# A change to a kernel

A Trainium2 kernel in raw Bass. Each change is traced through the code before it is run; then its result is given, and at the end why.

## The inputs

From the reference program:

~~~python
D_MODEL = 1024
BATCH = 1
SEQ = 1024
DEPTH = 1
CHUNK = 64
D_MIX = D_MODEL
D_A = D_MIX // 2
H_A = 4
C_A = D_A // H_A
MIX_BLOCK = 128
D_B = D_MIX - D_A
HEAD_DIM = 64
H_B = D_B // HEAD_DIM
KV_B = 2
GQA = H_B // KV_B
WINDOW = 128
WIN_CHUNKS = WINDOW // CHUNK
N_BUCKETS = 32
MAX_DISTANCE = 128
IN_WIDTH = 2 * D_A + D_B + 2 * KV_B * HEAD_DIM
D_FF = -(-8 * D_MODEL // (3 * 256)) * 256
EPS = 1e-6
NEG = -1e30
kernel_name = "hybrid_sgu_swa_sink_t5_trunk"
_drawn_inputs = setup_inputs
def setup_inputs(seed: int = 0) -> dict:
    key = jax.random.key(seed)
    ks = jax.random.split(key, 18)
    f32 = jnp.float32
    nrm = lambda k, shape, s: jax.random.normal(k, shape, f32) * s
    return {
        "x": nrm(ks[0], (BATCH, SEQ, D_MODEL), 1.0),
        "mix_norm_g": 1.0 + nrm(ks[1], (DEPTH, D_MODEL), 0.05),
        "w_in": nrm(ks[2], (DEPTH, D_MODEL, IN_WIDTH), D_MODEL ** -0.5),
        "sgu_ln_g": 1.0 + nrm(ks[3], (DEPTH, D_A), 0.05),
        "sgu_ln_b": nrm(ks[4], (DEPTH, D_A), 0.02),
        "sgu_w": nrm(ks[5], (DEPTH, H_A, MIX_BLOCK, MIX_BLOCK), MIX_BLOCK ** -0.5),
        "sgu_b": 1.0 + nrm(ks[6], (DEPTH, H_A, MIX_BLOCK), 0.1),
        "sinks": nrm(ks[7], (DEPTH, H_B), 0.5),
        "rel_bias": nrm(ks[8], (N_BUCKETS, H_B), 0.5),
        "group_norm_g": 1.0 + nrm(ks[9], (DEPTH, D_MIX), 0.05),
        "w_out": nrm(ks[10], (DEPTH, D_MIX, D_MODEL), D_MIX ** -0.5),
        "ffn_norm_g": 1.0 + nrm(ks[11], (DEPTH, D_MODEL), 0.05),
        "w_gate": nrm(ks[12], (DEPTH, D_MODEL, D_FF), D_MODEL ** -0.5),
        "w_up": nrm(ks[13], (DEPTH, D_MODEL, D_FF), D_MODEL ** -0.5),
        "w_down": nrm(ks[14], (DEPTH, D_FF, D_MODEL), D_FF ** -0.5),
        "final_norm_g": 1.0 + nrm(ks[15], (D_MODEL,), 0.05),
    }
def setup_inputs(seed=0):
    import zlib
    import numpy as np
    out = dict(_drawn_inputs(seed))
    spreads = {}
    factors = {'sgu_ln_g': 11.454, 'sgu_ln_b': 27.865, 'sinks': 46.696, 'sgu_b': 3.105}
    for name, (base, spread) in spreads.items():
        noise = np.random.default_rng([zlib.crc32(name.encode()), seed]).standard_normal(out[name].shape)
        drawn = base * np.exp(spread * noise) if base else spread * noise
        out[name] = __import__('jax').numpy.asarray(drawn.astype(out[name].dtype))
    for name, factor in factors.items():
        out[name] = (out[name] * factor).astype(out[name].dtype)
    return out
~~~

## The kernel

This version passes the check below. Parts that the changes do not touch are left out, as marked.

~~~python
import concourse.bass as bass
from concourse import mybir
from contextlib import ExitStack
def bucket_runs(chunk, window, n_buckets, max_distance):
    nb = n_buckets // 2
    exact = nb // 2
    assert max_distance == exact * 2 ** ((nb - exact) // 2)
    def bucket(rel):
        n = abs(rel)
        far = n if n < exact else min(exact + (n * n // (exact * exact)).bit_length() - 1, nb - 1)
        return (nb if rel > 0 else 0) + far
    runs = []
    for at, rel in enumerate(range(1 - window, chunk)):
        if runs and runs[-1][0] == bucket(rel):
            runs[-1][2] = at + 1
# ... lines 16 to 22 stand in the diff
    P = 128
    ROWS, D = x.shape
    T = ROWS // P
    K = D // P
    HA = sgu_wT_in.shape[1]
    DA = HA * P
    NBUCK, HB = rel_bias.shape
# ... lines 30 to 32 left out
    CH = 64
    NCH = ROWS // CH
    WIN = 2 * CH
    KW = CH + P
# ... lines 37 to 41 left out
    C = 512
    HT = T // 2
    assert T == 8 and K == 8 and HA == 4 and G == 4 and D == 2 * C and DA == C
    BASE = -(-(nc.sbuf_usable_end - nc.sbuf_bytes_remaining) // 64) * 64
    def at(name, kb, shape, dtype=F32):
        n = 4
        for s in shape[1:]:
            n *= s
        offset = BASE + int(kb * 1024)
        assert offset + n <= nc.sbuf_usable_end, name
        return nc.alloc_sbuf_tensor_at(name, shape, dtype, offset=offset)
# ... lines 53 to 58 left out
    by_offset = at("by_offset", 120, [CH, HB, KW])
    rel_rep = at("rel_rep", 126, [CH, NBUCK, HB])
    w_hi = [at(f"w_hi{s}", 128 + 8 * s, [P, K, P], F32R) for s in range(2)]
    w_lo = [at(f"w_lo{s}", 132 + 8 * s, [P, K, P], F32R) for s in range(2)]
# ... lines 63 to 78 stand in the diff
    D_raw = {n: at(f"{n}_raw", a[1], [P, 4, C]) for n, a in D_AT.items()}
    D_lo = {n: at(f"{n}_lo", a[2], [P, 4, C], F32R) for n, a in D_AT.items()}
    xb = at("xb", 168, [P, 4, C])
# ... lines 82 to 94 left out
    qT = [at("qT0", 168, [P, NCH // 2, G, CH]), at("qT1", 176, [P, NCH // 2, G, CH])]
# ... lines 96 to 98 left out
    S = at("S", 16, [P, KV, 2, 2, WIN])
# ... lines 100 to 103 left out
    ya = at("ya", 96, [P, T, 2, HA, P], F32R)
    woA_hi, woA_lo = at("woA_hi", 64, [P, HA, D], F32R), at("woA_lo", 80, [P, HA, D], F32R)
# ... lines 106 to 120 left out
    COMBO_HI.update(B11=B11[:, :, 0], B21=B21[:, :, 0])
    COMBO_LO.update(B11=B11[:, :, 1], B21=B21[:, :, 1])
# ... lines 123 to 148 left out
    def cols(n):
        c0[0] += n
        assert c0[0] <= 256
# ... lines 152 to 158 stand in the diff
    sinks_rep, neg_sink = cols(HB), cols(HB)
    smax, neg_m, sink_d, den, sink_e, den_all, rden = (cols(HB) for _ in range(7))
    minus_half, mix_g = cols(T), cols(K)
    late = at("late", 207, [P, 64])
    ssq2, ms2, rstd2 = late[:, 0:T], late[:, T:2 * T], late[:, 2 * T:3 * T]
# ... lines 164 to 170 stand in the diff
    xt = x.rearrange("(t p) d -> t p d", p=P)
    assert tuple(xT.shape) == (2, K, P, C) and tuple(mix_gT.shape) == (P, K)
    ot = out.rearrange("(t p) d -> t p d", p=P)
    w_in_k = w_in.rearrange("(k p) n -> p k n", p=P)
# ... lines 175 to 187 left out
    D_SCALED, D_SPLITS = {"D2": 0, "D1": 4, "D3": 8, "D4": 16}, ("D2", "D1", "D3", "D4")
# ... lines 189 to 195 left out
    YA_TOTALS = ((V[:, 2], 4), (roots[1], 6))
# ... lines 197 to 227 left out
    DOWN_BANK.update(P6=DOWN_BANK["P1"], P7=DOWN_BANK["P1"], P4=DOWN_BANK["P1"], P5=DOWN_BANK["P2"], P3=DOWN_BANK["P2"])
# ... lines 229 to 244 left out
    ROOT_BANK, MIX_BANK = 2, (3, 4)
    STORES = [[slice(0, D)]] * (T - 1) + [[slice(0, C), slice(C, D)]]
    with ExitStack() as ctx:
        ps = ctx.enter_context(nc.psum_tensor("ps", [P, 8, C], F32))
        def sem(name):
            return ctx.enter_context(nc.semaphore(name))
        ident_set, ident_ready, consts_ready, zero_ready = (sem(n) for n in ("ident_set", "ident_ready", "consts_ready", "zero_ready"))
        wv0_in, rel_in, setup_in, ffng_in, fin_in = (
            sem(n) for n in ("wv0_in", "rel_in", "setup_in", "ffng_in", "fin_in"))
        bias_out, bias_in, rel_built = sem("bias_out"), sem("bias_in"), sem("rel_built")
        wT_ready, rowsum_done, Bc_ready, sinks_ready = (sem(n) for n in ("wT_ready", "rowsum_done", "Bc_ready", "sinks_ready"))
        x_in = [sem(f"x_in{s}") for s in range(4)]
        x_sq, x_mse, x_rstd, rstd_T, root_rows_ready, roots_out, roots_in, hT0_hi_ready, hT_hi_ready, hT_ready = (
            sem(n) for n in ("x_sq", "x_mse", "x_rstd", "rstd_T", "root_rows_ready", "roots_out", "roots_in", "hT0_hi_ready", "hT_hi_ready", "hT_ready"))
# ... lines 259 to 261 left out
        va_done, v_ready, v_bn, v_stats, v_mse, v_rstd, vn_ready = (
            sem(n) for n in ("va_done", "v_ready", "v_bn", "v_stats", "v_mse", "v_rstd", "vn_ready"))
# ... lines 264 to 284 left out
        T2_raw, T4_raw, combo_raw, combo_hi, combo_ready = (sem(n) for n in ("T2_raw", "T4_raw", "combo_raw", "combo_hi", "combo_ready"))
# ... lines 286 to 297 left out
        def _(sp):
# ... lines 299 to 302 left out
            def xT_load(h, k):
                if h:
                    sp.wait_ge(hT_hi_ready, max(k, 1))
                sp.dma_start(hT_raw[h][:, k, :], xT[h, k]).then_inc(block_in[k], 16)
# ... lines 307 to 321 left out
            sp.dma_start(rel_rep[:].rearrange("p b h -> p (b h)"),
                         rel_bias.rearrange("b h -> (b h)").partition_broadcast(CH)).then_inc(rel_in, 16)
            sp.dma_start(gains, gainsT).then_inc(setup_in, 16)
            sp.dma_start(sgu_wT[:], sgu_wT_in).then_inc(setup_in, 16)
            sp.dma_start(sinks_rep, sinks.partition_broadcast(P)).then_inc(setup_in, 16)
            sp.dma_start(bsB[:].rearrange("p h n -> p (h n)"), sgu_b.rearrange("h n -> (h n)").partition_broadcast(P)).then_inc(setup_in, 16)
            for r in range(4):
                xT_load(1, 2 * r)
                x_load(r)
                xT_load(1, 2 * r + 1)
            item_load(0)
# ... lines 333 to 338 stand in the diff
            for i in range(4):
                in_block(wA_raw[i], i, 0, 0, slot_in[i])
            sp.wait_ge(bias_out, 16)
            for i in range(4):
                in_block(s2[i], i, 0, 0, slot_in[i])
            sp.wait_ge(va_done, T)
            for k in range(4):
                sp.dma_start(D_raw["D1"][:, k, :], xT[0, k]).then_inc(block_in[k], 16)
# ... lines 347 to 353 stand in the diff
            sp.wait_ge(vn_ready, T)
            sp.wait_ge(w_split, 2)
            for i in range(4):
# ... lines 357 to 361 left out
            for k in range(4):
                sp.wait_ge(w_summed, k + 1)
                sp.dma_start(D_raw["D3"][:, k, :], xT[0, 4 + k]).then_inc(block_in[k], 16)
                sp.dma_start(stg_x[k][:], xT[0, k]).then_inc(block_in[k], 16)
            sp.wait_ge(prod_done, in_at("P1", 3))
            for k in range(4):
                sp.dma_start(D_raw["D4"][:, k, :], xT[1, 4 + k]).then_inc(block_in[4 + k], 16)
# ... lines 369 to 382 left out
            sp.wait_ge(ya_mixed, 2 * HA)
            sp.dma_start(ffn_gB[:], ffn_norm_g.partition_broadcast(P)).then_inc(ffng_in, 16)
# ... lines 385 to 388 left out
            sp.dma_start(V2_pairs[CH:P, :, 0], V2_pairs[0:CH, :, 1]).then_inc(vshift_in, 16)
            sp.dma_start(V2_pairs[0:CH, 1:, 0], V2_pairs[CH:P, :NCH // 2 - 1, 1]).then_inc(vshift_in, 16)
# ... lines 391 to 542 left out
            for s in range(NSLOT, NSTEP):
# ... lines 544 to 549 left out
                if s == NSLOT + 2 * T:
                    sp.dma_start(fin_g[:], final_norm_g.partition_broadcast(P)).then_inc(fin_in, 16)
# ... lines 552 to 559 left out
        def _(pool):
            nc.gpsimd.memset(ident[:], 0.0).then_inc(ident_set, 1)
            nc.gpsimd.memset(minus_half, -0.5).then_inc(consts_ready, 1)
            pool.wait_ge(ident_set, 1)
            nc.gpsimd.affine_select(out=ident[:], in_=ident[:], compare_op=ALU.not_equal, fill=1.0, base=0,
                                    pattern=[[-1, P]], channel_multiplier=1).then_inc(ident_ready, 1)
            def root(src, ms, dst, n, mse, done, value):
                nc.gpsimd.tensor_scalar(ms, src, 1.0 / n, EPS, ALU.mult, ALU.add).then_inc(mse, 1)
                pool.wait_ge(mse, value)
                nc.gpsimd.tensor_tensor(dst, ms, minus_half[:, 0:dst.shape[1]], ALU.pow).then_inc(done, 1)
            def x_roots(h):
                cs = slice(HT * h, HT * h + HT)
                pool.wait_ge(x_sq, HT * h + HT)
                root(ssq_x[:, cs], ms_x[:, cs], rstd_x[:, cs], D, x_mse, x_rstd, h + 1)
            def v_root(r):
                pool.wait_ge(v_stats, r + 1)
                nc.gpsimd.tensor_scalar(ms_v[:, r:r + 1], mv_v[:, 2 * r + 1:2 * r + 2], EPS, None, ALU.add).then_inc(v_mse, 1)
# ... lines 577 to 583 stand in the diff
            runs = bucket_runs(CH, WIN, NBUCK, 128)
            for n, (b, lo, hi) in enumerate(runs):
                last = nc.gpsimd.tensor_copy(by_offset[:, :, lo:hi],
                                             rel_rep[:, b, :].unsqueeze(2).to_broadcast([CH, HB, hi - lo]))
# ... lines 588 to 597 left out
            for k in range(4):
                pool.wait_ge(block_in[k], LOADED[k] + 48)
                combine(D_raw["D1"][:, k], D_raw["D1"][:, k], xb[:, k], ALU.subtract).then_inc(d_summed, 1)
            for k in range(4):
                pool.wait_ge(d_scaled, D_SCALED["D1"] + k + 1)
                combine(D_raw["D2"][:, k], D_raw["D2"][:, k], D_raw["D1"][:, k], ALU.subtract).then_inc(d_summed, 1)
            for i in range(4):
                pool.wait_ge(slot_in[8 + i], 2 * BLOCK[i])
                combine(s1[i][:], s1[i][:], stg[i][:], ALU.add).then_inc(w_summed, 1)
            for i in range(4):
                pool.wait_ge(slot_in[i], 2 * BLOCK[i])
                pool.wait_ge(w_summed, i + 1)
                combine(s2[i][:], s1[i][:], s2[i][:], ALU.subtract).then_inc(w_summed, 1)
            for k in range(4):
                pool.wait_ge(d_scaled, D_SCALED["D3"] + 2 * k + 2)
                combine(D_raw["D3"][:, k], D_raw["D3"][:, k], stg_x[k][:], ALU.subtract).then_inc(d_summed, 1)
            for k in range(4):
                pool.wait_ge(d_scaled, D_SCALED["D4"] + k + 1)
                combine(D_raw["D4"][:, k], D_raw["D4"][:, k], D_raw["D2"][:, k], ALU.subtract).then_inc(d_summed, 1)
            def gate(g):
                h, half = GATES[g]
                if g == 0:
                    pool.wait_ge(ya_mixed, 2 * HA)
                pool.wait_ge(u_ready, g + 1)
                slot = vn[:, h, HT * half:HT * half + HT].rearrange("p t n -> p (t n)")
                combine(slot, slot, GATE_U[g], ALU.mult).then_inc(ya_gated, 1)
            def ya_sum(n):
# ... lines 625 to 628 left out
                combine(V[:, dst], V[:, dst], V[:, src], ALU.add).then_inc(ya_summed, 1)
# ... lines 630 to 633 left out
            for i in range(4):
                pool.wait_ge(slot_in[8 + i], 3 * BLOCK[i])
                combine(s1[i][:], s1[i][:], s2[i][:], ALU.subtract).then_inc(w_summed, 1)
                if i % 2:
                    gate(i // 2)
            for i in range(4):
                pool.wait_ge(slot_in[i], 4 * BLOCK[i])
                combine(wA_raw[i][:], stg[i][:], wA_raw[i][:], ALU.subtract).then_inc(w_summed, 1)
# ... lines 642 to 645 left out
            nc.gpsimd.memset(V2_pairs[0:CH, 0, 0], 0.0).then_inc(zero_ready, 1)
# ... lines 647 to 652 left out
            def w_sum(i, n, m):
                sub = nc.gpsimd.tensor_tensor
                if n == "S1":
# ... lines 656 to 658 left out
                    sub(w_r["P5", m][:], A21s[m][:], A22s[m][:], ALU.add).then_inc(w_summed, 1)
                elif n == "S2":
# ... lines 661 to 666 left out
                    sub(w_r["P6", m][:], w_r["P5", m][:], (w_r["P1", m] if i else A11x[m])[:], ALU.subtract).then_inc(w_summed, 1)
                elif n == "S3":
                    if i:
                        pool.wait_ge(prod_done, done_at(i - 1, "P7", m))
                    sub(w_r["P7", m][:], (w_r["P1", m] if i else A11x[m])[:], A21s[m][:], ALU.subtract).then_inc(w_summed, 1)
                else:
# ... lines 673 to 676 left out
                    sub(w_r["P3", m][:], w_r["P2", m][:], w_r["P6", m][:], ALU.subtract).then_inc(w_summed, 1)
            def yb_sums(r):
                pool.wait_ge(yb_squared, r + 1)
                nc.gpsimd.tensor_tensor(yb_sq[:, 0:2], yb_sq[:, 0:2], yb_sq[:, 2:4], ALU.add).then_inc(yb_halved, 1)
# ... lines 681 to 683 left out
                nc.gpsimd.tensor_tensor(yb_sum4[:], yb_sq[:, 0], yb_sq[:, 1], ALU.add).then_inc(yb_summed, 1)
# ... lines 685 to 705 left out
            def wd_sums(q):
                n = 4 * q
                pool.wait_ge(wd_in, 32 * (q + 1))
                for d, x, y in ((1, 1, 0), (3, 3, 1), (2, 2, 3), (0, 3, 0)):
                    nc.gpsimd.tensor_tensor(wd[:, d, :], wd[:, x, :], wd[:, y, :], ALU.subtract).then_inc(wd_summed, 1)
                    n += 1
                    pool.wait_ge(wd_summed, n)
            def a_sums(i):
# ... lines 714 to 716 left out
                nc.gpsimd.tensor_tensor(Q1[:], U2[:], U5[:], ALU.add).then_inc(a_summed, 1)
# ... lines 718 to 720 left out
                nc.gpsimd.tensor_tensor(Q2[:], Q1[:], U1[i % 2][:], ALU.subtract).then_inc(a_summed, 1)
                nc.gpsimd.tensor_tensor(U2[:], U1[i % 2][:], U2[:], ALU.subtract).then_inc(a_summed, 1)
# ... lines 723 to 726 left out
                nc.gpsimd.tensor_tensor(Q4[:], U4[:], Q2[:], ALU.subtract).then_inc(a_summed, 1)
# ... lines 728 to 749 left out
            nc.gpsimd.tensor_scalar(ms_h, ssq_h, 1.0 / D, EPS, ALU.mult, ALU.add).then_inc(half_mse, 1)
            pool.wait_ge(half_mse, 1)
            for r in range(HT, T - 1):
                pool.wait_ge(ssq_ready, r + 1)
                nc.gpsimd.tensor_scalar(ms_f[:, r:r + 1], ssq_f[:, r:r + 1], 1.0 / D, ms_h[:, r - HT:r - HT + 1], ALU.mult, ALU.add).then_inc(fin_mse, 1)
# ... lines 755 to 759 left out
        def _(pe):
            mm = nc.tensor.matmul
# ... lines 762 to 775 left out
            for n in range(WARM):
                nc.tensor.transpose(ps[:, 0, 0:P], ident[:], ident[:])
            for k in range(2):
# ... lines 779 to 783 left out
                for t in range(HT):
                    mm(ps[:, t, :], hT_hi[0][:, k, t * P:(t + 1) * P], wv_hi[:, k], start=k == 0, stop=False)
                pe.wait_ge(wv_split, k + 1)
                for t in range(HT):
                    mm(ps[:, t, :], hT_hi[0][:, k, t * P:(t + 1) * P], wv_lo[:, k], start=False, stop=False)
                pe.wait_ge(hT_ready, k + 1)
                for t in range(HT):
                    mm(ps[:, t, :], hT_lo[0][:, k, t * P:(t + 1) * P], wv_hi[:, k], start=False, stop=False)
            for k in range(2, K):
# ... lines 793 to 807 stand in the diff
                if j >= 2:
                    pe.wait_ge(c_out, j - 1)
                s = ITEMS.index(c)
# ... lines 811 to 814 left out
            IN_ROWS.update({p: (D_hi[n][:], D_lo[n][:]) for p, n in (("P6", "D2"), ("P5", "D1"), ("P7", "D3"), ("P4", "D4"))})
            def in_product(p, i):
                pe.wait_ge(w_split, in_split_at(p, i))
                if p == "P1":
                    if i < 2:
                        pe.wait_ge(c_out, 3 + i)
                    elif i == 2:
                        pe.wait_ge(root_rows_ready, 1)
                    else:
                        pe.wait_ge(v_ready, T)
                elif p == "P2":
                    if i < 2:
                        pe.wait_ge(v_ready, T)
# ... lines 828 to 855 left out
            def spatial(m):
# ... lines 857 to 860 left out
                else:
                    pe.wait_ge(Bc_ready, 1)
# ... lines 863 to 875 left out
            def value_windows(w):
                pe.wait_ge(ya_mixed, 2 * HA)
# ... lines 878 to 892 left out
            def logits(r):
# ... lines 894 to 900 left out
                for ci in range(2):
                    c = 2 * r + ci
                    for tp in range(2):
                        for g in range(KV):
                            rows = slice(g * DH, (g + 1) * DH)
                            q = qT[r // HT][rows, c % (NCH // 2), 2 * tp:2 * tp + 2, :].rearrange("p t q -> p (t q)")
                            last = mm(ps[:, 3 + g, (2 * ci + tp) * P:(2 * ci + tp + 1) * P], q, kT[rows, c * CH:c * CH + WIN],
                                      start=True, stop=True)
                last.then_inc(logits_done, 1)
            def probs_T(r, ci):
# ... lines 911 to 915 left out
                for g in range(KV):
                    for tp in range(2):
                        last = nc.tensor.transpose(ps[:, 5, (2 * g + tp) * P:(2 * g + tp + 1) * P], S[:, g, ci, tp, :], ident[:])
                last.then_inc(p_T, 1)
            def values(r):
                pe.wait_ge(pT_ready, 2 * r + 2)
                if r:
# ... lines 923 to 929 stand in the diff
                        last = mm(ps[g * DH:(g + 1) * DH, 6, ci * G * CH:(ci + 1) * G * CH], V2[:, 2 * r + ci, g, :], pT[:, ci, g * G * CH:(g + 1) * G * CH],
                                  start=True, stop=True)
                last.then_inc(pv_done, 1)
            def yb_rows(r):
                if r < T - 1:
                    pe.wait_ge(yb_summed, r + 1)
                    nc.tensor.transpose(ps[:, 6, 0:P], yb_sum4[:], ident[:]).then_inc(yb_T, 1)
                    return
                pe.wait_ge(ybraw_ready, r + 1)
                for t in range(G):
                    last = nc.tensor.transpose(ps[:, 6, t * P:(t + 1) * P], yb_raw[:, t, :], ident[:])
# ... lines 941 to 955 left out
            def out_unit(r, n):
# ... lines 957 to 962 left out
                if n < 2:
                    if u == 0:
                        pe.wait_ge(wo_split, HA)
# ... lines 966 to 974 left out
                for k in range(4):
                    if n == 2 and r == 0:
                        pe.wait_ge(wo_split, HA + k + 1)
# ... lines 978 to 1103 left out
        def _(act_e):
            actv = nc.scalar.activation
            def square(r):
                act_e.wait_ge(x_in[r % 4], 16 * (r // 4 + 1))
                actv(xs[r % 4][:], xs[r % 4][:], ACT.Square, accum_out=ssq_x[:, r:r + 1]).then_inc(x_sq, 1)
            def xT_block(h, k):
                act_e.wait_ge(block_in[k], LOADED[k] + 16 * h)
                actv(hT_hi[h][:, k, :], hT_raw[h][:, k, :], ACT.Copy, scale=mix_g[:, k:k + 1]).then_inc(hT_hi_ready, 1)
            def wv_block(k):
# ... lines 1113 to 1116 left out
                actv(wv_hi[:, k, :], wv_raw[k // 2][:, k % 2, :], ACT.Copy).then_inc(wv_hi_ready, 1)
            def gated_rows(r):
# ... lines 1119 to 1122 left out
                actv(v_sb[r % 4][:], ps[:, r, :], ACT.Gelu_apprx_tanh, scale=rstd_x[:, r:r + 1]).then_inc(v_ready, 1)
            def item(c):
                n = ITEMS.index(c)
                act_e.wait_ge(raw_in[n], 16)
                actv(w_hi[n][:].rearrange("p k n -> p (k n)"), raw[n][:], ACT.Copy).then_inc(w_hi_ready, 1)
            act_e.dma_start(mix_g, mix_gT).then_inc(wv0_in, 16)
# ... lines 1129 to 1141 left out
            item("v")
            square(6)
            square(7)
# ... lines 1145 to 1155 stand in the diff
                if p == "P1":
                    act_e.wait_ge(slot_in[i], 2 * BLOCK[i])
                elif p == "P2":
# ... lines 1159 to 1175 left out
                actv(hi[:], src[:], ACT.Copy).then_inc(w_hi_ready, 1)
            def d_scale(n, k):
                if n == "D1":
                    act_e.wait_ge(d_summed, k + 1)
                else:
                    act_e.wait_ge(block_in[k if n == "D3" else 4 + k], LOADED[k if n == "D3" else 4 + k] + {"D2": 32, "D3": 80, "D4": 48}[n])
                g = k if n == "D1" else 4 + k
                actv(D_raw[n][:, k], D_raw[n][:, k], ACT.Copy, scale=mix_g[:, g:g + 1]).then_inc(d_scaled, 1)
                if n == "D3":
                    actv(stg_x[k][:], stg_x[k][:], ACT.Copy, scale=mix_g[:, k:k + 1]).then_inc(d_scaled, 1)
            def d_to_hi(n, k):
                if n == "D1":
                    act_e.wait_ge(d_scaled, D_SCALED["D1"] + k + 1)
                else:
                    act_e.wait_ge(d_summed, 4 + k + 1 if n == "D2" else 8 + k + 1 if n == "D3" else 12 + k + 1)
                actv(D_hi[n][:, k], D_raw[n][:, k], ACT.Copy).then_inc(combo_hi, 1)
            def product_copy(p, i):
# ... lines 1193 to 1196 left out
                actv(dst[:, i], ps[:, in_bank(p, i), :], ACT.Copy).then_inc(copied, 1)
# ... lines 1198 to 1203 left out
            def ya_hi_rows(g):
# ... lines 1205 to 1210 left out
                actv(ya[:, HT * half:HT * half + HT, 0, h, :], ya_slot(g), ACT.Copy).then_inc(ya_hi_ready, 1)
# ... lines 1212 to 1218 left out
            def value_copy(w):
                act_e.wait_ge(vwin_T, w + 1)
                actv(V2_pairs[:, 4 * w:4 * w + 4, 1], ps[:, 3 + w, :].rearrange("p (c n) -> p c n", n=P), ACT.Copy).then_inc(vwin_ready, 1)
# ... lines 1222 to 1228 stand in the diff
            for i in range(4):
                in_weight_hi("P1", i)
            for k in range(4):
                d_scale("D2", k)
            for k in range(4):
                d_scale("D1", k)
            for k in range(4):
                d_to_hi("D2", k)
# ... lines 1237 to 1305 left out
            def probs_to_sbuf(r, ci):
# ... lines 1307 to 1309 left out
                actv(pT[:, ci, :], ps[:, 5, :], ACT.Copy).then_inc(pT_ready, 1)
            def yb_to_sbuf(r):
# ... lines 1312 to 1314 left out
                actv(yb_raw[:].rearrange("p t (c q) -> p t c q", c=2), ps[:, 6, :].rearrange("p (c t q) -> p t c q", c=2, t=G),
                     ACT.Copy).then_inc(ybraw_ready, 1)
# ... lines 1317 to 1319 left out
                actv(yb[r % 2][:, 0], yb_raw[:], ACT.Copy).then_inc(yb_hi_ready, 1)
# ... lines 1321 to 1331 left out
            def woB_piece(t):
# ... lines 1333 to 1340 left out
                actv(woB_hi[:, t, :], woB_raw[tile][:], ACT.Copy, scale=grp_g[:, HA + t:HA + t + 1]).then_inc(wo_hi_ready, 1)
# ... lines 1342 to 1346 left out
            def h2_split(r, kh):
# ... lines 1348 to 1350 left out
                if r == 0:
                    act_e.wait_ge(*((ya_ready, 2 * HA) if kh else (wo_split, 2 * HA)))
                if r < HT:
                    actv((B11, B21)[kh][:, r, 0].rearrange(flat), src, ACT.Copy)
                    actv(T14_raw[:, r, kh].rearrange(flat), src, ACT.Copy).then_inc(combo_raw, 1)
# ... lines 1356 to 1444 left out
            def copy_product(i, n):
# ... lines 1446 to 1480 left out
                actv(dst[:], ps[:, bank(i, p, m), :], ACT.Copy).then_inc(copied, 1)
# ... lines 1482 to 1490 left out
            def step_to_hi(s):
                n = s % NSLOT
                act_e.wait_ge(slot_in[n], IN_SLOT[n] + 32 * (s // NSLOT + 1))
                actv(ra_hi[n][:], ra[n][:], ACT.Copy).then_inc(step_hi, 1)
                actv(rb_hi[n][:], rb[n][:], ACT.Copy).then_inc(step_hi, 1)
# ... lines 1496 to 1578 left out
            actv(Y[:, T - 1, C:D], Y[:, T - 1, C:D], ACT.Copy, scale=rstd_f[:, T - 1:T]).then_inc(fin_ready, 1)
        @block.vector
        def _(dve):
            tt, ts, stt = nc.vector.tensor_tensor, nc.vector.tensor_scalar, nc.vector.scalar_tensor_tensor
            copy = nc.vector.tensor_copy
            def xT_lo(h, k):
# ... lines 1585 to 1588 left out
                stt(hT_lo[h][:, k, :], hT_raw[h][:, k, :], mix_g[:, k:k + 1], hT_hi[h][:, k, :].bitcast(F32), ALU.mult, ALU.subtract).then_inc(hT_ready, 1)
            def wv_block(k):
                dve.wait_ge(wv_hi_ready, k + 1)
                tt(wv_lo[:, k, :], wv_raw[k // 2][:, k % 2, :], wv_hi[:, k, :].bitcast(F32), ALU.subtract).then_inc(wv_split, 1)
            def v_normal(r):
                dve.wait_ge(v_ready, r + 1)
# ... lines 1595 to 1599 left out
            def v_centre(r):
                dve.wait_ge(v_rstd, r + 1)
                ts(vn[:, :, r, :], v_sb[r % 4][:].rearrange("p (h n) -> p h n", h=HA), mv_v[:, 2 * r:2 * r + 1], rstd_v[:, r:r + 1], ALU.subtract, ALU.mult).then_inc(vn_ready, 1)
            def item(c):
                n = ITEMS.index(c)
                dve.wait_ge(w_hi_ready, n + 1)
                tt(w_lo[n][:].rearrange("p k n -> p (k n)"), raw[n][:], w_hi[n][:].rearrange("p k n -> p (k n)").bitcast(F32), ALU.subtract).then_inc(w_split, 1)
            def woA_piece(m):
                dve.wait_ge(wo_hi_ready, m + 1)
# ... lines 1609 to 1626 stand in the diff
                        rows = slice(t2 * CH, (t2 + 1) * CH)
                        last = ts(neg_sink[rows].rearrange("p (g c a) -> p g c a", g=KV, c=2)[:, :, ci, :],
                                  sinks_rep[rows].rearrange("p (g a b) -> p g a b", g=KV, a=2)[:, :, :, t2], -1.0, None, ALU.mult)
                last.then_inc(sinks_ready, 1)
            dve.wait_ge(wv0_in, 32)
            dve.wait_ge(block_in[0], LOADED[0])
            ts(hT_hi[0][:, 0, :], hT_raw[0][:, 0, :], mix_g[:, 0:1], None, ALU.mult).then_inc(hT0_hi_ready, 1)
            for k in range(K):
# ... lines 1635 to 1641 stand in the diff
                v_normal(r)
                if r:
                    v_centre(r - 1)
# ... lines 1645 to 1651 stand in the diff
                    v_centre(r - 1)
            v_centre(T - 1)
# ... lines 1654 to 1663 stand in the diff
                hi, lo = (wA_hi[i], wA_lo[i]) if p in ("P1", "P6", "P7") else (wB_hi[i], (s2_lo if p == "P4" else wB_lo)[i])
                src = {"P1": wA_raw, "P2": wB_raw, "P6": s2, "P5": s1, "P7": wA_raw, "P3": s1, "P4": s2}[p][i]
                tt(lo[:], src[:], hi[:].bitcast(F32), ALU.subtract).then_inc(w_split, 1)
            def d_to_lo(n, k):
# ... lines 1668 to 1673 stand in the diff
                dve.wait_ge(mix_done, m + 1)
                if m == 0:
                    dve.wait_ge(Bc_ready, 1)
                stt(vn[:, h, HT * half:HT * half + HT], ps[:, MIX_BANK[m % 2], :].rearrange("p (t n) -> p t n", n=P), ln_g[:, h:h + 1],
                    Bc[:, h, :].unsqueeze(1).to_broadcast([P, HT, P]), ALU.mult, ALU.add).then_inc(ya_mixed, 1)
            def product_add(p, i):
# ... lines 1680 to 1684 left out
                tt(dst[:, i], ps[:, in_bank(p, i), :], dst[:, i], ALU.add).then_inc(c_summed, 1)
            def corner(p, i):
# ... lines 1687 to 1693 left out
                if i < 2:
# ... lines 1695 to 1699 left out
                    stt(qT[half][:, :, 2 * i + f, :], src.rearrange(chunks, q=CH), SCALE, roots[half][:].rearrange(chunks, q=CH), ALU.mult, ALU.mult).then_inc(c_out, 1)
                else:
                    tt(GATE_U[2 * CORNERS.index(p) + i - 2], src, roots[half][:], ALU.mult).then_inc(c_out, 1)
            def ya_lo_rows(g):
# ... lines 1704 to 1706 left out
                tt(ya[:, rows, 1, h, :], vn[:, h, rows], ya[:, rows, 0, h, :].bitcast(F32), ALU.subtract).then_inc(ya_ready, 1)
            def ya_sum(n):
# ... lines 1709 to 1711 left out
                tt(roots[1][:] if n == 5 else V[:, dst], V[:, dst], V[:, src], ALU.add).then_inc(ya_summed, 1)
            def ya_total_sums(half):
                dve.wait_ge(ya_total, half + 1)
                nc.vector.tensor_reduce(ssqA[:, HT * half:HT * half + HT], ps[:, 7, :].rearrange("p (t n) -> p t n", n=P), AX.X, ALU.add).then_inc(ssqA_ready, 1)
            evict(0)
# ... lines 1717 to 1722 stand in the diff
            evict(3)
            d_to_lo("D2", 2)
            d_to_lo("D2", 3)
# ... lines 1726 to 1809 left out
            def maxima(r):
                nc.vector.tensor_reduce(smax, S[:].rearrange("p g c a j -> p (g c a) j"), AX.X, ALU.max).then_inc(s_max, 1)
                dve.wait_ge(s_max, r + 1)
                stt(neg_m, smax, -1.0, neg_sink, ALU.mult, ALU.min).then_inc(negm_ready, 1)
                dve.wait_ge(negm_ready, r + 1)
                tt(sink_d, neg_m, neg_sink, ALU.subtract).then_inc(sinkd_ready, 1)
            def normal_probs(r):
                dve.wait_ge(p_ready, r + 1)
                dve.wait_ge(sinke_ready, r + 1)
                tt(den_all, den, sink_e, ALU.add).then_inc(den_ready, 1)
# ... lines 1820 to 1823 left out
                tt(flat, flat, rden.unsqueeze(2).to_broadcast([P, HB, WIN]), ALU.mult).then_inc(pn_ready, 1)
            def yb_lo(r):
                dve.wait_ge(yb_hi_ready, r + 1)
                tt(yb[r % 2][:, 1], yb_raw[:], yb[r % 2][:, 0].bitcast(F32), ALU.subtract).then_inc(yb_ready, 1)
            def yb_totals(r):
                dve.wait_ge(yb_T, r + 1)
                nc.vector.tensor_reduce(ssqB[:, r:r + 1], ps[:, 6, 0:P], AX.X, ALU.add).then_inc(yb_totalled, 1)
            def woB_piece(t):
                dve.wait_ge(wo_hi_ready, HA + t + 1)
                if t == 2:
                    dve.wait_ge(ya_summed, 6)
                stt(woB_lo[:, t, :], woB_raw[IN_ORDER["P4"][t]][:], grp_g[:, HA + t:HA + t + 1], woB_hi[:, t, :].bitcast(F32), ALU.mult, ALU.subtract).then_inc(wo_split, 1)
            def add_out(r, n):
# ... lines 1837 to 1847 left out
                stt(xr[r % 3][:, cs], ps[:, u % 3, :], scale, xr[r % 3][:, cs], ALU.mult, ALU.add).then_inc(out_added, 1)
# ... lines 1849 to 1984 left out
            def sum_product(i, n):
# ... lines 1986 to 1990 left out
                tt(dst[:], ps[:, bank(i, p, m), :], dst[:], ALU.add).then_inc(c_summed, 1)
            def gate(i, n):
                dve.wait_ge(silu_done, 4 * i + n + 1)
                if n < 3:
                    u = (U1[i % 2], U5, U2)[n]
                    dve.wait_ge(c_summed, IN_ADDS + 6 * i + 2 * n + 2)
                    tt(u[:], (G1, G5, G2)[n][:], u[:], ALU.mult).then_inc(a_ready, 1)
                else:
# ... lines 1999 to 2004 left out
                    tt(U4[:], ps[:, bank(i, "P4", 1), :], G5[:], ALU.mult).then_inc(a_ready, 1)
            def step_to_lo(s):
# ... lines 2007 to 2010 left out
                tt(rb_lo[n][:], rb[n][:], rb_hi[n][:].bitcast(F32), ALU.subtract).then_inc(step_split, 1)
# ... lines 2012 to 2075 left out
            def add_product(q, n):
# ... lines 2077 to 2089 left out
                tt(Y[:, r0 + n, cs], ps[:, DOWN_BANK[p][n], :], Y[:, r0 + n, cs], ALU.add).then_inc(y_added, 1)
            def final(r):
                dve.wait_ge(fin_rstd, r + 1)
                for cs in STORES[r][:1]:
                    stt(Y[:, r, cs], Y[:, r, cs], rstd_f[:, r:r + 1], fin_g[:, cs], ALU.mult, ALU.mult).then_inc(fin_ready, 1)
# ... lines 2095 to 2104 left out
            for n in range(HT):
                add_product(len(PR) - 1, n)
                if n == HT - 1:
                    dve.wait_ge(y_added, HT * len(PR) + 1)
                    dve.wait_ge(half_mse, 1)
                    dve.wait_ge(fin_mse, T - 1)
                    nc.vector.tensor_tensor_reduce(junk[:, C:D], Y[:, T - 1, 0:C], Y[:, T - 1, 0:C], 1.0 / D, ms_h[:, HT - 1:HT], ALU.mult, ALU.add, ms_f[:, T - 1:T]).then_inc(fin_mse, 1)
                final(HT + n)
# ... lines 2113 to 2119 stand in the diff
    import concourse.bacc as _bacc
    from concourse import mybir as _mybir
    from concourse.bass_utils import run_bass_kernel_spmd as _run
    nc = _bacc.Bacc("TRN2", target_bir_lowering=False, num_devices=1)
    arrays, args = {}, []
    x, g = _np.asarray(inputs["x"]), _np.asarray(inputs["mix_norm_g"])
    laid = {"xT": x.reshape(2, x.shape[1] // 2, -1, 128).transpose(0, 2, 3, 1), "mix_gT": g.reshape(-1, 128).T}
    laid["sgu_wT"] = _np.asarray(inputs["sgu_w"])[0].transpose(2, 0, 1)
# ... lines 2128 to 2130 left out
    laid["gainsT"] = _np.concatenate(columns, axis=1)
    for name in _INS:
        a = _np.ascontiguousarray(laid[name] if name in laid else inputs[name])
        if name not in laid and name not in ("rel_bias", "final_norm_g"):
            a = a.reshape(a.shape[1:])
        arrays[f"in_{name}"] = a
        args.append(nc.dram_tensor(f"in_{name}", a.shape, _mybir.dt.from_np(a.dtype), kind="ExternalInput").ap())
    shape = arrays["in_x"].shape
    out = nc.dram_tensor("out_0", shape, _mybir.dt.float32, kind="ExternalOutput").ap()
    hybrid_trunk_layer(nc, *args, out)
    r = _run(nc, [arrays], core_ids=[0])
    return r.results[0]["out_0"].reshape((1,) + shape)
~~~

## The check

Each version is built for the chip and then run in the instruction-level simulator with its race detector on. The run must end, and the outputs must be finite and agree with the reference within bounds. A version can fail by a data race, a semaphore race, a deadlock, NaN or inf, wrong values, a read of memory that it has not written, or a refusal by the build. The simulator fills memory that was never written with NaN and refuses most reads of bytes that still belong to an earlier tile.

## Change 1, to the kernel above

~~~diff
--- before.py
+++ after.py
@@ -16,7 +16,7 @@
         else:
             runs.append([bucket(rel), at, at + 1])
     return runs
-def hybrid_trunk_layer(nc, x, xT, mix_gT, w_in, sgu_wT_in, gainsT, sgu_b, sinks, rel_bias,
+def hybrid_trunk_layer(nc, x, xT, mix_gT, w_in, sgu_w, sgu_wT_in, gainsT, sgu_b, sinks, rel_bias,
                        w_out, ffn_norm_g, w_gate, w_up, w_down, final_norm_g, out):
     F32, F32R = mybir.dt.float32, mybir.dt.float32r
     ALU, ACT, AX = mybir.AluOpType, mybir.ActivationFunctionType, mybir.AxisListType
@@ -63,16 +63,14 @@
     wv_raw = [at(f"wv_raw{j}", 144 + 4 * j, [P, 2, C]) for j in range(4)]
     raw = [at(f"raw{s}", 160 + 4 * s, [P, D]) for s in range(2)]
     vn = at("vn", 144, [P, HA, T, P])
-    bsB = at("bsB", 188, [P, HA, P])
-    roots_all, root_rows = at("roots", 184, [P, 2, C]), at("root_rows", 206, [T, P])
+    bsB, sgu_rows = at("bsB", 182, [P, HA, P]), at("sgu_rows", 188, [P, HA, P])
+    roots_all, root_rows = at("roots", 184, [P, 2, C]), at("root_rows", 206, [T + HA, P])
     roots = [roots_all[:, h] for h in range(2)]
     kT, vT = at("kT", 192, [P, CH + ROWS]), at("vT", 196.25, [P, CH + ROWS])
     ident = at("ident", 200.5, [P, P])
     small = at("small", 201, [P, 256])
     sgu_wT, Bc = at("sgu_wT", 202, [P, HA, P]), at("Bc", 204, [P, HA, P])
     NV = K + 2 * HA
-    ones = at("ones", 206.5, [P, P], F32R)
-    sgu_hi, sgu_lo = at("sgu_hi", 176, [P, HA, P], F32R), at("sgu_lo", 178, [P, HA, P], F32R)
     PR = ("P1", "P2", "P6", "P5", "P7", "P3", "P4")
     D_AT = {"D2": (64, 72, 176), "D1": (80, 88, 88), "D3": (0, 16, 16), "D4": (32, 48, 48)}
     D_hi = {n: at(f"{n}_hi", a[0], [P, 4, C], F32R) for n, a in D_AT.items()}
@@ -152,7 +150,8 @@
         return small[:, c0[0] - n:c0[0]]
     gains = cols(NV)
     grp_g, ln_g, ln_b = gains[:, 0:K], gains[:, K:K + HA], gains[:, K + HA:NV]
-    ssq_x, ms_x, rstd_x = cols(T), cols(T), cols(T)
+    ssq_x, ms_x, root_cols = cols(T), cols(T), cols(T + HA)
+    rstd_x, sgu_sums = root_cols[:, 0:T], root_cols[:, T:T + HA]
     st_v, mv_v, ms_v, rstd_v = cols(6), cols(2 * T), cols(T), cols(T)
     ssqA, msA, rA = cols(T), cols(T), cols(T)
     ssqB, msB, rB = cols(T), cols(T), cols(T)
@@ -164,7 +163,7 @@
     ssq_f, ms_f, rstd_f = late[:, 3 * T:4 * T], late[:, 4 * T:5 * T], late[:, 5 * T:6 * T]
     ssq_h, ms_h = late[:, 6 * T:6 * T + HT], late[:, 6 * T + HT:7 * T]
     bias_dram = nc.dram_tensor("bias_by_offset", [CH, HB, KW], F32, kind="Internal")
-    root_dram = nc.dram_tensor("row_roots", [T, P], F32, kind="Internal")
+    root_dram = nc.dram_tensor("row_roots", [T + HA, P], F32, kind="Internal")
     x2_dram = nc.dram_tensor("x2_rows", [T, P, D], F32, kind="Internal")
     a_dram = {n: nc.dram_tensor(f"act_{n}", [IT, P, C], F32, kind="Internal") for n in ("A11", "A12", "A22", "S1", "S2", "S3", "S4")}
     wT_dram = nc.dram_tensor("w_down_T", [IT, 4, P, C], F32, kind="Internal")
@@ -333,6 +332,7 @@
             x_load(4)
             x_load(5)
             item_load(1)
+            sp.dma_start(sgu_rows[:], sgu_w.rearrange("h p q -> p h q")).then_inc(setup_in, 16)
             x_load(6)
             x_load(7)
             sp.wait_ge(x_sq, T)
@@ -347,7 +347,7 @@
                 sp.dma_start(xb[:, k, :], xT[1, k]).then_inc(block_in[k], 16)
             for k in range(4):
                 sp.dma_start(D_raw["D2"][:, k, :], xT[0, 4 + k]).then_inc(block_in[4 + k], 16)
-            sp.wait_ge(Bc_ready, 1)
+            sp.wait_ge(rowsum_done, 1)
             for t2 in range(2):
                 skew = bass.AP(tensor=bias_dram, offset=CH - 1 + t2 * KW, ap=[[HB * KW - 1, CH], [2 * KW, HB // 2], [1, WIN]])
                 sp.dma_start(bias[t2 * CH:(t2 + 1) * CH].rearrange("p g a j -> p (g a) j"), skew).then_inc(bias_in, 16)
@@ -577,7 +577,6 @@
                 pool.wait_ge(v_mse, r + 1)
                 nc.gpsimd.tensor_tensor(rstd_v[:, r:r + 1], ms_v[:, r:r + 1], minus_half[:, 0:1], ALU.pow).then_inc(v_rstd, 1)
             pool.wait_ge(consts_ready, 1)
-            nc.gpsimd.memset(ones[:].bitcast(F32), 1.0).then_inc(zero_ready, 1)
             nc.gpsimd.memset(kT[:, 0:CH], 0.0).then_inc(zero_ready, 1)
             nc.gpsimd.memset(vT[:, 0:CH], 0.0).then_inc(zero_ready, 1)
             pool.wait_ge(rel_in, 16)
@@ -793,15 +792,11 @@
                 gate_block(0, k)
             for k in range(K):
                 gate_block(1, k)
-                if k == 4:
-                    pe.wait_ge(wT_ready, 3)
-                    pe.wait_ge(zero_ready, 3)
-                    pe.wait_ge(v_ready, HT)
-                    mm(ps[:, 3, :], ones[:], sgu_hi[:].rearrange("q h p -> q (h p)"), start=True, stop=False)
-                    mm(ps[:, 3, :], ones[:], sgu_lo[:].rearrange("q h p -> q (h p)"), start=False, stop=True).then_inc(rowsum_done, 1)
                 if k == 5:
                     pe.wait_ge(x_rstd, 2)
-                    nc.tensor.transpose(ps[0:T, ROOT_BANK, 0:P], rstd_x, ident[:]).then_inc(rstd_T, 1)
+                    pe.wait_ge(rowsum_done, 1)
+                    pe.wait_ge(v_ready, HT)
+                    nc.tensor.transpose(ps[0:T + HA, ROOT_BANK, 0:P], root_cols, ident[:]).then_inc(rstd_T, 1)
             def unit(j):
                 c, half = UNITS[j]
                 pe.wait_ge(w_split, ITEMS.index(c) + 1)
@@ -923,7 +918,7 @@
                     pe.wait_ge(yb_totalled, r)
                 else:
                     pe.wait_ge(c_summed, added_at("P3", 3))
-                    pe.wait_ge(zero_ready, 4)
+                    pe.wait_ge(zero_ready, 3)
                     pe.wait_ge(vshift_in, 32)
                 for ci in range(2):
                     for g in range(KV):
@@ -1145,11 +1140,12 @@
             act_e.wait_ge(rel_built, 1)
             act_e.dma_start(bias_dram.ap()[:, :, 0:CH + WIN - 1], by_offset[:, :, 0:CH + WIN - 1]).then_inc(bias_out, 16)
             act_e.wait_ge(rstd_T, 1)
-            actv(root_rows[:], ps[0:T, ROOT_BANK, 0:P], ACT.Copy).then_inc(root_rows_ready, 1)
+            actv(root_rows[:], ps[0:T + HA, ROOT_BANK, 0:P], ACT.Copy).then_inc(root_rows_ready, 1)
             act_e.wait_ge(root_rows_ready, 1)
             act_e.dma_start(root_dram.ap(), root_rows[:]).then_inc(roots_out, 16)
             act_e.wait_ge(roots_out, 16)
-            act_e.dma_start(roots_all[:].rearrange("p h n -> p (h n)"), root_dram.ap().rearrange("t p -> (t p)").partition_broadcast(P)).then_inc(roots_in, 16)
+            act_e.dma_start(roots_all[:].rearrange("p h n -> p (h n)"), root_dram.ap()[0:T].rearrange("t p -> (t p)").partition_broadcast(P)).then_inc(roots_in, 16)
+            act_e.dma_start(Bc[:].rearrange("p h n -> p (h n)"), root_dram.ap()[T:T + HA].rearrange("t p -> (t p)").partition_broadcast(P)).then_inc(roots_in, 16)
             for r in range(HT, T):
                 gated_rows(r)
             def in_weight_hi(p, i):
@@ -1222,7 +1218,7 @@
             def woA_piece(m):
                 act_e.wait_ge(raw_in[m % 2], 32 + 16 * (m // 2))
                 if m == 0:
-                    act_e.wait_ge(setup_in, 64)
+                    act_e.wait_ge(setup_in, 80)
                     act_e.wait_ge(prod_done, in_at("P6", 3))
                     act_e.wait_ge(d_summed, 16)
                 actv(woA_hi[:, m, :], raw[m % 2][:], ACT.Copy, scale=grp_g[:, m:m + 1]).then_inc(wo_hi_ready, 1)
@@ -1609,18 +1605,17 @@
                 if m == 0:
                     dve.wait_ge(prod_done, in_at("P5", 3))
                 stt(woA_lo[:, m, :], raw[m % 2][:], grp_g[:, m:m + 1], woA_hi[:, m, :].bitcast(F32), ALU.mult, ALU.subtract).then_inc(wo_split, 1)
-            def setup_copies():
-                dve.wait_ge(setup_in, 64)
+            def row_sums():
+                dve.wait_ge(setup_in, 80)
                 nc.vector.memset(sgu_wT[CH:P, :, 0:CH], 0.0).then_inc(wT_ready, 1)
-                dve.wait_ge(wT_ready, 1)
-                copy(sgu_hi[:], sgu_wT[:]).then_inc(wT_ready, 1)
+                nc.vector.memset(sgu_rows[0:CH, :, CH:P], 0.0).then_inc(wT_ready, 1)
                 dve.wait_ge(wT_ready, 2)
-                tt(sgu_lo[:], sgu_wT[:], sgu_hi[:].bitcast(F32), ALU.subtract).then_inc(wT_ready, 1)
+                nc.vector.tensor_reduce(sgu_sums, sgu_rows[:], AX.X, ALU.add).then_inc(rowsum_done, 1)
             def offsets():
-                dve.wait_ge(rowsum_done, 1)
-                dve.wait_ge(setup_in, 64)
+                dve.wait_ge(roots_in, 32)
+                dve.wait_ge(setup_in, 80)
                 for h in range(HA):
-                    last = stt(Bc[:, h, :], ps[:, 3, h * P:(h + 1) * P], ln_b[:, h:h + 1], bsB[:, h, :], ALU.mult, ALU.add)
+                    last = stt(Bc[:, h, :], Bc[:, h, :], ln_b[:, h:h + 1], bsB[:, h, :], ALU.mult, ALU.add)
                 last.then_inc(Bc_ready, 1)
                 for ci in range(2):
                     for t2 in range(2):
@@ -1635,7 +1630,6 @@
                 wv_block(k)
                 xT_lo(0, k)
             xT_lo(1, 0)
-            setup_copies()
             for k in range(1, K):
                 xT_lo(1, k)
             for r in range(HT):
@@ -1645,7 +1639,7 @@
             v_centre(HT - 1)
             item("k")
             item("v")
-            offsets()
+            row_sums()
             for r in range(HT, T):
                 v_normal(r)
                 if r > HT:
@@ -1654,10 +1648,10 @@
             def evict(j):
                 c, half = UNITS[j]
                 dve.wait_ge(prod_done, j + 1)
-                dve.wait_ge(roots_in, 16)
+                dve.wait_ge(roots_in, 32)
                 rows = slice(CH + half * C, CH + (half + 1) * C)
                 if j == 0:
-                    dve.wait_ge(zero_ready, 3)
+                    dve.wait_ge(zero_ready, 2)
                 tt((kT if c == "k" else vT)[:, rows], ps[:, j % 2, :], roots[half][:], ALU.mult).then_inc(c_out, 1)
             def in_weight_lo(p, i):
                 dve.wait_ge(w_hi_ready, in_split_at(p, i))
@@ -1668,6 +1662,8 @@
                 dve.wait_ge(combo_hi, 4 * D_SPLITS.index(n) + k + 1)
                 if n == "D1":
                     dve.wait_ge(d_summed, 4 + k + 1)
+                if n == "D2" and k == 3:
+                    dve.wait_ge(Bc_ready, 1)
                 tt(D_lo[n][:, k], D_raw[n][:, k], D_hi[n][:, k].bitcast(F32), ALU.subtract).then_inc(combo_ready, 1)
             def ya_mix(m):
                 h, half = m // 2, m % 2
@@ -1717,6 +1713,7 @@
             for i in range(4):
                 in_weight_lo("P1", i)
             evict(1)
+            offsets()
             evict(2)
             d_to_lo("D2", 0)
             d_to_lo("D2", 1)
@@ -2113,7 +2110,7 @@
                 if n == HT - 2:
                     dve.wait_ge(half_mse, 1)
                     tt(Y[:, T - 1, C:D], Y[:, T - 1, C:D], fin_g[:, C:D], ALU.mult).then_inc(y_added, 1)
-_INS = ["x", "xT", "mix_gT", "w_in", "sgu_wT", "gainsT", "sgu_b", "sinks", "rel_bias",
+_INS = ["x", "xT", "mix_gT", "w_in", "sgu_w", "sgu_wT", "gainsT", "sgu_b", "sinks", "rel_bias",
         "w_out", "ffn_norm_g", "w_gate", "w_up", "w_down", "final_norm_g"]
 def kernel(**inputs):
     import numpy as _np
~~~

### Trace

1. Hunks in diff order.
   - Signature: `sgu_w` is added before `sgu_wT_in`.
   - Map: `bsB` moves 188→182, `sgu_rows` is new at 188, `root_rows` grows to 12 rows, and `ones`, `sgu_hi` and `sgu_lo` go.
   - Columns: `root_cols` has T+HA = 12 columns, split into `rstd_x` and `sgu_sums`. `root_dram` becomes 12×128.
   - SP: a fifth `setup_in` load is added; the bias load waits on `rowsum_done` instead of `Bc_ready`.
   - Pool: the `ones` memset is gone, so `zero_ready` totals 3.
   - PE: the two bank 3 matmuls go; the bank 2 transpose takes 12 columns and waits on `rowsum_done` and `v_ready`. `values` waits on `zero_ready` 3.
   - ACT: a 12-row copy and a second broadcast into `Bc`, making `roots_in` 32. `woA_piece` waits on `setup_in` 80.
   - DVE: `setup_copies` becomes `row_sums`; `offsets` moves between `evict(1)` and `evict(2)`; `d_to_lo("D2", 3)` waits on `Bc_ready`.
   - `_INS` gains `sgu_w`.

2. Arguments. `_INS` order is x, xT, mix_gT, w_in, sgu_w, sgu_wT, which matches the signature. `sgu_w` is not in `laid`, so `a.reshape(a.shape[1:])` turns (1,4,128,128) into (4,128,128). `"h p q -> p h q"` gives [128,4,128], the shape of `sgu_rows`. The operands agree.

3. Does the mask match? `laid["sgu_wT"]` is `transpose(2, 0, 1)` of [h,p,q], so `sgu_wT[q,h,p]`. Zeroing `sgu_wT[CH:P, :, 0:CH]` clears q≥64, p<64. Zeroing `sgu_rows[0:CH, :, CH:P]` clears p<64, q≥64. These are the same entries. The reduction over X sums q and leaves `sgu_sums[p,h]`. The old ones-matmul gave the sum over q at column (h,p) on every partition. The transpose puts h in row 8+h with p along columns, and DRAM rows 8..11 flattened are (h p), which the broadcast puts in `Bc[:, h, p]`. Then `Bc*ln_b + bsB` is the old formula. Values close.

4. Column space: gains 16; ssq and ms 16; root_cols 12 (44); st_v 6, mv_v 16, ms_v and rstd_v 16 (82); the A and B groups 48 (130); sinks 16 (146); seven by eight 56 (202); minus_half and mix_g 16 (218). That is below 256. `root_rows` spans 206 to 206.5 KiB on 12 partitions, the same bytes per partition as before, and `late` starts at 207.

5. Who else holds 182–184? `D_lo["D2"]` starts at 176 with 2 KiB per k: k=2 is 180–182 and k=3 is 182–184, exactly `bsB`. `d_to_lo("D2", 2)` misses it. `d_to_lo("D2", 3)` follows `dve.wait_ge(Bc_ready, 1)`, incremented by the last of the four `stt` reads of `bsB` on the in-order VectorE queue. `xb` ends at 176 and `roots` starts at 184. `qT1` at 176 is written by `corner`, after the D2 products. Buffers declared in lines 82 to 94 are left out, so an early tenant of 182–184 cannot be excluded from the print.

6. Who else holds 188–190? `bsB` was loaded there at the start with no wait, so a later load finds the place free. The tenant after it appears to be `bias`, whose declaration is left out, and whose load used to wait on `Bc_ready`, the last read of `bsB`. Now the last read of `sgu_rows` is the `tensor_reduce`, which carries `rowsum_done`, and SP waits `rowsum_done` 1 before the bias load. The guard follows the tenant.

7. `setup_in`: gains, sgu_wT, sinks_rep, bsB and sgu_rows give 5×16 = 80. The printed waits in `row_sums`, `offsets` and `woA_piece` are all 80, the total, so no partial fill can meet them. The Trainium skill's DMA page warns that only the full count means landed when DMAs share a semaphore; 80 is the full count.

8. `roots_in`: two loads give 32, and the printed waits (`evict`, `offsets`) are 32. Both loads follow `act_e.wait_ge(roots_out, 16)`, so `root_dram` is complete, rows 8..11 included. `Bc` is read and rewritten by `offsets` only after 32. Each `stt` overwrites its own slice element for element.

9. `zero_ready`: the kT memset makes 1, vT 2, V2_pairs 3. `evict(0)` waits 2. Could the third replace one of the first two? The V2_pairs memset stands after `gate(1)`, which needs `u_ready`, itself downstream of `evict(0)`. It cannot. `values` waits 3, the total.

10. The removed PE wait `zero_ready` 3: who now orders the PE read of `kT[:, 0:CH]` in `logits(0)`? DVE waits `zero_ready` 2 before `evict(0)`, which increments `c_out`, and PE waits `c_out` 1 and more in `unit(2)` and 3 in `in_product("P1", 0)`. The chain holds for `vT` too.

11. The removed PE wait `wT_ready` 3: the spatial product reads `sgu_wT`. DVE waits `setup_in` 80, memsets, and waits `wT_ready` 2 (both memsets) before the reduction. PE then waits `rowsum_done` 1 at k == 5. Both the load and the memset are ordered before later PE work.

12. Deadlock? PE now waits on DVE at `gate_block(1, 5)`. Before `row_sums`, DVE does the wv and xT splits, `v_normal(0..3)`, `v_centre` up to 3, and items k and v. `v_ready` 4 came before PE k == 4 in the old order, so it needs no PE work past that. `w_hi_ready` 2 comes from ACT `item("v")`, which stands before `act_e.wait_ge(rstd_T, 1)`. `v_rstd` 4 comes from Pool, needing `rel_in`, `x_sq` and `v_stats`. `v_normal(4)` needs `v_ready` 5, which ACT gives after `rstd_T`, but it stands after `row_sums`. The unseen waits of `xT_lo` also preceded the old `offsets`, which passed with a PE signal from k == 4. No cycle appears.

13. `offsets` at its new place: it waits `roots_in` 32, already met by `evict(0)`, and `setup_in` 80, already met. `unit(2)` waits `c_out` 1, `unit(3)` waits 2; both come before or without `offsets`. PE `spatial` waits `Bc_ready` after the units. SP no longer depends on `Bc_ready` at the bias load. No cycle.

14. Banks. The transpose writes bank 2, partitions 0–11, inside quadrant 0. ACT reads bank 2 for `gated_rows(2)`; PE waits `v_ready` HT before the transpose, so those reads are done. ACT copies partitions 0–11 after `rstd_T`; the P1 product i == 2 waits `root_rows_ready`. Bank 3 loses its rowsum writer and its reader in `offsets`. The old `v_ready` HT wait also guarded units in banks 0 and 1; it still stands before them. PSUM writes are fp32 by transpose, and ACT reads PSUM, which its engine may do.

15. Is every transposed column written? `rstd_x` columns 0..7 by `x_rstd` 2, `sgu_sums` by `rowsum_done` 1, on all 128 partitions. No NaN enters through the identity product.

16. Weighing: counts, layouts and orders all close on printed lines. The riskiest new access is `D_lo["D2"][:, 3]` over the moved `bsB`, closed by `dve.wait_ge(Bc_ready, 1)`. The remaining risk is an early tenant of 182–184, or of `Bc` before its earlier DMA write, in lines left out. The forecast is a pass.

Verdict before the run: it passes the check (chance of passing: 88 in 100).

### Result

The version passed the check. It also gave the right result on a Trainium2 chip.

## Why change 1 passed

A near version failed with a data race:

~~~text
RaceCondition: Single-core race (core 0)
WRITE(D2_lo_96) without proper synchronization with prior op READ(bsB_78) which is DVE instruction #61, but this WRITE is only synchronized with DVE instructions through #60.
Prior Instruction I-8624 : DVE TensorScalarPtr wait:S[setup_in]>=80 out=[dt.float32@Bc_87_set:[[512, 128], [1, 128]]] in=[dt.float32@Bc_87_set:[[512, 128], [1, 128]], dt.float32@small_85_set+12:[[256, 128], [1, 1]], dt.float32@bsB_78_set:[[512, 128], [1, 128]]] op0=AluOpType.mult reverse0=False op1=AluOpType.add reverse1=False apply_transpose=False is_tensor_scalar_addr=False is_scalar_tensor_tensor=True is_tensor_tensor_scan=False negate_second_output=False 
[cut]
~~~

From that version to this one:

~~~diff
--- before.py
+++ after.py
@@ -1663,4 +1663,6 @@
                 if n == "D1":
                     dve.wait_ge(d_summed, 4 + k + 1)
+                if n == "D2" and k == 3:
+                    dve.wait_ge(Bc_ready, 1)
                 tt(D_lo[n][:, k], D_raw[n][:, k], D_hi[n][:, k].bitcast(F32), ALU.subtract).then_inc(combo_ready, 1)
             def ya_mix(m):
~~~

The place most easily broken is the moved `bsB`. At 182 KiB, with 2 KiB per partition, it lies exactly under `D_lo["D2"][:, 3]`, since `D_lo["D2"]` starts at 176 KiB with 2 KiB per k. `offsets` reads `bsB` four times, and later `d_to_lo("D2", 3)` writes over it. The line `dve.wait_ge(Bc_ready, 1)` makes that write wait for an increment carried by the fourth read.

The near version lacks only this wait. Its message names the write `D2_lo_96` and the prior read of `bsB_78` in DVE instruction #61, with synchronization only through #60. That read is the h = 0 `stt`: its scalar is `small_85_set+12`, which is `ln_b[:, 0:1]`, and `Bc` and `bsB` carry no offset. The writer's instruction is not printed; by the layout it is likely the `tt` for k = 3, on the same engine.

The deciding rule comes from the message: queue position alone does not order a VectorE write after an earlier VectorE read, and a semaphore wait or an explicit drain must. The skill pages call the VectorE queue strict FIFO and measure only a stale read after a write. Whether the unguarded overwrite harms a chip was not run.

The other moved guards hold too: `rowsum_done` before the bias load, and `roots_in` 32 before `offsets`.

The trace in hindsight. Step 5 decided it: it found the exact overlap of `bsB` with k = 3 and the `Bc_ready` wait that covers it, the same pair of buffers the near version's message names. The column sum of 218, `setup_in` 80, `roots_in` 32 and `zero_ready` 3 all recount correctly. Steps 5, 6 and 16 left doubts on unprinted declarations: an early tenant of 182 to 184, the place of `bias`, and the earlier use of `Bc`. Step 9 rested on an unprinted `u_ready` increment, and step 12 on unprinted waits of `xT_lo` and the Pool. The simulator pass closes these doubts for the checker, and the chip run gave the right result.

To carry over. When a buffer is moved under a later-written tile, compute which slice of that tile covers it, and check that a semaphore wait or an explicit drain orders the first write of that slice after the last read of the buffer, even when both are on VectorE.
